# A change to a kernel

A Trainium2 kernel in raw Bass. Each change is traced through the code before it is run; then its result is given, and at the end why.

## The inputs

From the reference program:

~~~python
D_MODEL = 1024
BATCH = 1
SEQ = 256
DEPTH = 1
GRID_W = 64
NA_HEADS = 8
NA_HEAD_DIM = 64
NA_WIN_ROWS_MAX = 8
NA_WIN_COLS = 16
NA_WIDTH = NA_HEADS * NA_HEAD_DIM
MLA_HEADS = 8
MLA_Q_RANK = 256
MLA_KV_RANK = 128
MLA_NOPE_DIM = 64
MLA_ROPE_DIM = 32
MLA_V_DIM = 64
MLA_QK_DIM = MLA_NOPE_DIM + MLA_ROPE_DIM
MLA_WIDTH = MLA_HEADS * MLA_V_DIM
ROPE_THETA = 10000.0
ATTN_BLOCK = 128
IN_SPLITS = (NA_WIDTH, NA_WIDTH, NA_WIDTH, MLA_Q_RANK, MLA_KV_RANK, MLA_ROPE_DIM, D_MODEL, D_MODEL)
IN_COLS = 3 * NA_WIDTH + MLA_Q_RANK + MLA_KV_RANK + MLA_ROPE_DIM + 2 * D_MODEL
N_EXPERTS = 64
TOP_K = 8
N_GROUPS = 8
TOPK_GROUPS = 4
EXPERT_FF = 256
SHARED_FF = 256
ROUTED_SCALE = 2.5
MOE_CHUNK = 128
EPS = 1e-6
NEG_BIG = -1e30
DEPTH_2 = 2
CTX_LEN = 256
CHUNK = 128
A_HEADS = 4
A_HEAD_DIM = 128
A_W = A_HEADS * A_HEAD_DIM
B_GROUPS = 4
B_GROUP_DIM = 128
B_W = B_GROUPS * B_GROUP_DIM
AB_IN = 3 * A_W + 2 * B_W
AB_OUT = A_W + B_W
C_HEADS = 16
C_KV_HEADS = 4
C_HEAD_DIM = 64
def setup_inputs(seed=0):
    out = dict(first_inputs(seed))
    for name, value in second_inputs(seed + 1).items():
        if name != "x":
            out[name + "_2"] = value
    return out
def setup_inputs(seed=0):
    import zlib
    import numpy as np
    out = dict(_drawn_inputs(seed))
    spreads = {}
    factors = {'g_norm1': 8.0,
     'g_na_q': 8.0,
     'g_na_k': 8.0,
     'na_rpb': 8.0,
     'g_q_lat': 8.0,
     'w_uq': 3.748,
     'g_kv_lat': 8.0,
     'g_mla_q': 8.0,
     'g_mla_k': 8.0,
     'ctx_2': 4.189,
     'norm_g_2': 7.477,
     'ada_b_2': 3.0,
     'v_norm_g_2': 8.0,
     'spatial_b_2': 8.0,
     'sink_logit_2': 8.0,
     'final_g_2': 2.884}
    for name, (base, spread) in spreads.items():
        noise = np.random.default_rng([zlib.crc32(name.encode()), seed]).standard_normal(out[name].shape)
        drawn = base * np.exp(spread * noise) if base else spread * noise
        out[name] = __import__('jax').numpy.asarray(drawn.astype(out[name].dtype))
    for name, factor in factors.items():
        out[name] = (out[name] * factor).astype(out[name].dtype)
    return out
~~~

## The kernel

This version passes the check below. Parts that the changes do not touch are left out, as marked.

~~~python
from contextlib import ExitStack
import numpy as np
import concourse.bass as bass
from concourse import mybir
ALU = mybir.AluOpType
ACT = mybir.ActivationFunctionType
F32 = mybir.dt.float32
BF16 = mybir.dt.bfloat16
F32R = mybir.dt.float32r
I32 = mybir.dt.int32
U32 = mybir.dt.uint32
AXX = mybir.AxisListType.X
P = 128
D = 1024
KT = D // P
T = 256
TT = T // P
E = 64
# ... lines 19 to 21 left out
FF = 256
# ... lines 23 to 29 stand in the diff
NONE = ROUNDS * E
GSTEP = 3 * (E + 1) + 1
# ... lines 32 to 48 left out
def slots_of(kind):
    at, out = 0, []
    for w, g, place in PARTS[kind]:
        out.append((g, place, at, w))
        at += w
    return out
# ... lines 55 to 71 stand in the diff
C2_WIDTHS = dict(dft_c=256, dft_l=4 * 256, cos2=256, sin2=256, wmask=2 * 512)
V_WIDTHS = dict(c=8, c2=16, b_ada=48, g1=8, gq=1, gk=1, gql=2, gkv=1, gmq=1, gmk=1, g2=8, ng2=16,
                b2=48, vg=4, fg=8, ebias=64, sink=16)
def offsets(widths):
    at, out = 0, {}
# ... lines 77 to 81 left out
C2_AT, C2_W = offsets(C2_WIDTHS)
V_AT, V_W = offsets(V_WIDTHS)
V_EARLY, C_EARLY = V_AT["g1"][1], C_AT["bones"][1]
def build(nc, x_d, ctx_d, consts_d, consts2_d, vecs_d, pos_d, rpb_d, spat_d, router_d, slabs_d, exp_d, out_d):
    with ExitStack() as ctx:
        def sb(name, shape, dt=F32):
            return ctx.enter_context(nc.sbuf_tensor(name, shape, dt))
        sems = {}
        def S(name):
            if name not in sems:
                sems[name] = ctx.enter_context(nc.semaphore(name))
            return sems[name]
        ring = sb("ring", [P, RING, SLAB])
# ... lines 95 to 102 left out
        mod1 = sb("mod1", [P, 48])
        mod2 = sb("mod2", [P, 48, 2])
# ... lines 105 to 121 stand in the diff
            return src[:, lo + a:(hi if b is None else lo + b)]
# ... lines 123 to 150 stand in the diff
        hid = ar(5760, 256)
        aT = ar(6016, 256, 2, 128)
# ... lines 153 to 172 stand in the diff
            return (hT[:, 4 + i % 4, 0:T], y_c[:, 4 + i % 4, :], y_c[:, i % 4, :], hT[:, 4 + i % 4, 0:T])[i // 4]
        small2 = pr[:, :, :].rearrange("p a b -> p (a b)")
        posx = small2[:, 0:2 * NONE + 2].rearrange("p (a b) -> p a b", a=2)
        gates = small2[:, 514:642].rearrange("p (a b) -> p a b", a=2)
        ranked = small2[:, 642:770].rearrange("p (a b) -> p a b", a=2)
# ... lines 178 to 183 left out
        first2 = small2[:, 966:970].rearrange("p (a b) -> p a b", a=2)
        count_rank = small2[0:1, 970:1034]
        order = small2[0:1, 1034:1034 + E + 1].bitcast(I32)
# ... lines 187 to 194 left out
        lg = small[:, 0:128].rearrange("p (a b) -> p a b", a=2)
# ... lines 196 to 203 left out
        rep = small[:, 704:832].rearrange("p (a b) -> p a b", a=2)
# ... lines 205 to 233 stand in the diff
        psum_done = [S(f"psum_done{b}") for b in range(8)]
# ... lines 235 to 239 left out
        def done(eng, name):
            b, n = place[name]
            eng.wait_ge(psum_done[b], n + 1)
        def bk(name):
            return bank[place[name][0]]
        def emptied(ins, name):
            ins.then_inc(psum_done[place[name][0]], 1)
# ... lines 247 to 251 left out
        slab_end = []
# ... lines 253 to 260 left out
        def c_head(h):
            b, g = 64 * (h % 2), h // 8
            return dict(q=lambda t: q2[b:b + 64, h // 2, t * P:(t + 1) * P], k=[k2[b:b + 64, g, :]],
                        v=lambda j: v2[:, j, 128 * g + b:128 * g + b + 64], o=b)
# ... lines 265 to 275 stand in the diff
        SIDE_SUMS = {1: range(0, 4), 2: range(4, 6), 3: range(6, 8), 5: range(8, 10), 6: range(10, 12)}
        side_slabs = []
        ADA_BATCHES = {1: ("ada1", 8, 16), 2: ("ada2", 0, 12), 3: ("ada2", 12, 12)}
# ... lines 279 to 294 left out
        def _(pe):
            mmul = nc.tensor.matmul
            def open_group(name, b):
                if uses[b]:
                    pe.wait_ge(psum_done[b], uses[b])
                place[name] = (b, uses[b])
                uses[b] += 1
# ... lines 302 to 314 stand in the diff
                batch, r = ada_batch(which, j)
# ... lines 316 to 319 left out
                at = 15 - r if which == "ada1" else 22 - 2 * r
# ... lines 321 to 359 left out
            def two_sums(tag, name, b, side=0):
                o = open_group(name, b)
                lo, hi = T * side, T * side + T
# ... lines 363 to 370 left out
            def t_half(name, n, t, side, ready=None):
                lo, hi = T * side, T * side + T
# ... lines 373 to 678 left out
            for k in range(KT):
                h_tile("h2", k)
                lo = 64 * (k % 2)
# ... lines 682 to 699 left out
            t_tiles("shg", ("shg", 0), 2, [0, 7], 256)
            pe.wait_ge(S("mask"), 1)
# ... lines 702 to 706 left out
            mmul(o[:, 128:192], ones[:], mask[:, 1, :], start=False, stop=True)
            mmul(o[0:64, 192:193], mask[:, 0, :], ones[:, 0:1], start=True, stop=False)
# ... lines 709 to 743 stand in the diff
                open_group(("sums", b), b)
# ... lines 745 to 752 left out
            def scatter(m, last=False):
                done(pe, ("y", m, 0))
                done(pe, ("y", m, 1))
                for b in range(4):
                    for q in range(2):
                        mm = mmul(bank[b][:, :], selT[:, b // 2, :], yhalf[:, q, 512 * (b % 2):512 * (b % 2) + 512],
                                  start=m == 0 and q == 0, stop=last and q == 1)
# ... lines 760 to 773 stand in the diff
                n = held["oab"]
                o = open_group(("oabc", d), b)
                for j, k in enumerate((4, 5, 6, 7, 0, 1, 2, 3)):
                    if d == 0:
                        if k >= 4:
                            done(pe, ("fbc", k - 4))
                        else:
                            pe.wait_ge(S("y_c"), k + 1)
                    mm = mmul(o[:, 0:T], eight(n)[:, k, P * (d % 2):P * (d % 2) + P], y_c[:, k, :], start=(j == 0), stop=(j == KT - 1))
# ... lines 783 to 807 stand in the diff
                elif kind == "v":
# ... lines 809 to 825 left out
                else:
                    pe.wait_ge(S("vc_norm"), 2)
                    for t in range(TT):
                        mm = mmul(o[:, P * t:P * t + P], vtok_c[:, t, P * i:P * i + P], spat[:, i, :], start=True, stop=True)
# ... lines 830 to 835 stand in the diff
# ... lines 836 to 838 left out
                for half in range(2):
# ... lines 840 to 862 left out
                    else:
# ... lines 864 to 870 stand in the diff
# ... lines 871 to 901 left out
            def more_tokens(m):
                def arrived(j, u):
                    pe.wait_ge(S("more_in"), 192 * m + 192)
                    return ring[:, (len(slabs) + UN * j + u) % RING, :].rearrange("p (k c) -> p k c", c=512)
                pe.wait_ge(S("more_on_vector"), 7 * m + 1)
                for half in range(2):
                    if half:
# ... lines 909 to 917 stand in the diff
                        mm = mmul(bank[6][64 * u:64 * u + 64, 0:3], chosen[0][:, t, 64 * u:64 * u + 64], gnow[:, t, u, :], start=(t == 0), stop=(t == 1))
# ... lines 919 to 959 left out
            for g in range(4):
                done(pe, ("sums", g))
                o = open_group(("ac", g), (5, 6, 7, 0)[g])
                for k in range(4):
                    at = 512 * (g % 2) + P * k
# ... lines 965 to 971 left out
                tok_tiles(f"vab{s}", ("ab", s), 2, [6, 7], ready="h3" if s == 0 else None)
# ... lines 973 to 998 left out
            for i in range(16):
                if i % 2 == 0:
                    _, n = take_slab(("ab", 2 + i // 2))
# ... lines 1002 to 1034 left out
                tok_tile(("v2", t), cv, t, 1 + t)
# ... lines 1036 to 1039 left out
                tok_tile(("v2", t), cv, t, 3 + t)
# ... lines 1041 to 1147 left out
        def _(pool):
# ... lines 1149 to 1158 left out
            for h in range(8):
# ... lines 1160 to 1169 left out
                for t in range(TT):
# ... lines 1171 to 1174 left out
                    g.tensor_tensor(bmask[:, h % 2, 256 * t:256 * t + 256].rearrange("p (a b) -> p a b", a=4),
                                    rev, mb, ALU.add).then_inc(S("bias_made"), 1)
            def partial_sums(tag, side=0):
                lo, hi = T * side, T * side + T
                for k in range(1, KT - 1):
# ... lines 1180 to 1182 left out
                    g.tensor_tensor(hT[:, 0, lo:hi], hT[:, 0, lo:hi], hT[:, k, lo:hi], ALU.add).then_inc(S(tag + "_part"), 1)
            partial_sums("sq3c", side=1)
            pool.wait_ge(S("rstd_c"), 1)
            for k in range(KT):
# ... lines 1187 to 1194 stand in the diff
            partial_sums("sq4")
            full(pool, ("k2", 1))
            for k in range(KT):
                g.tensor_scalar(gdiag[:, k, :], cc("ident"), vv("fg", k, k + 1), None, ALU.mult).then_inc(S("gain_diag"), 1)
            partial_sums("sq5")
        @block.scalar
        def _(act):
            a = nc.scalar
            steps = [0]
            def link(ins):
                steps[0] += 1
                ins.then_inc(S("act_step"), 1)
                act.wait_ge(S("act_step"), steps[0])
# ... lines 1208 to 1222 left out
            def root(n, src, tag, cols, parts=P):
                act.wait_ge(S(tag + "_ms"), n)
                a.activation(src[0:parts, 0:cols], src[0:parts, 0:cols], ACT.Sqrt).then_inc(S(tag + "_rt"), 1)
# ... lines 1226 to 1242 left out
            for r in range(2):
                src = bass.AP(rpb_d.tensor, (5 - r) * 31 - 48, [[1, 64], [15 * 31, 8], [1, RUN]])
                act.dma_start(braw[64 * r:64 * r + 64, :, :], src).then_inc(S("bias_in"), 16)
            for s in range(4):
                for t in range(2):
# ... lines 1248 to 1251 left out
                    a.activation(sqt[:, j % 2, 0:256], bk((f"qk{s}", t))[:, 0:256], ACT.Square).then_inc(S("sq_qk"), 1)
# ... lines 1253 to 1255 left out
            a.activation(rope_c[0:96, :], angles[0:96, 4, :], ACT.Sin).then_inc(S("rope_tab"), 1)
# ... lines 1257 to 1269 left out
            emptied(a.copy(lat[:, 3, :], bk("krot4")[:, 0:256]), "krot4")
# ... lines 1271 to 1278 stand in the diff
                    full(act, (f"gt{s}", t))
# ... lines 1280 to 1310 left out
            def exponents(kind, i):
                nk = KINDS[kind][2]
                for h in (2 * i, 2 * i + 1):
# ... lines 1314 to 1318 left out
                    for t in range(TT):
                        o = probs(kind, h)[:, nk * t:nk * t + nk]
                        src = bk((kind, "s", h))[:, 256 * t:256 * t + 256] if kind == "mla" else o
# ... lines 1322 to 1335 left out
            for p in range(8):
                turned(*EARLY[p])
                if p < 6:
# ... lines 1339 to 1344 stand in the diff
                square("sq3c", k, side=1)
            root(1, rstd[:, T:2 * T], "n3c", T)
# ... lines 1347 to 1353 left out
            full(act, "rtT")
# ... lines 1355 to 1388 stand in the diff
                elif kind == "v":
                    full(act, name)
                    emptied(a.copy(vtok_c[:, i % 2, 256 * (i // 2):256 * (i // 2) + 256], bk(name)[:, 0:256]), name)
                elif kind == "fa":
# ... lines 1393 to 1402 stand in the diff
                for c in range(2):
                    full(act, ("y", m, c))
                    a.copy(yhalf[:, 0, 512 * c:512 * c + 512], bk(("y", m, c))[:, :]).then_inc(S("y1_made"), 1)
# ... lines 1406 to 1408 left out
            def more_tokens(m):
                for half in range(2):
                    act.wait_ge(S("more_on_tensor"), 7 * m + (half + 1))
                    a.copy(xg[:, 4 * half:4 * half + 4, :].rearrange("p a b -> p (a b)"), bank[4][:, :]).then_inc(S("more_on_scalar"), 1)
                act.wait_ge(S("more_on_tensor"), 7 * m + 4)
                a.activation(sgt, bank[5][:, 0:FF], ACT.Silu).then_inc(S("more_on_scalar"), 1)
                for c in range(2):
                    act.wait_ge(S("more_on_tensor"), 7 * m + (c + 6))
                    a.copy(yparts_more[:, 0, 512 * c:512 * c + 512], bank[6 + c][:, :]).then_inc(S("more_on_scalar"), 1)
                act.wait_ge(S("more_on_vector"), 7 * m + 6)
                a.copy(yparts_more[:, 1, :], yrest).then_inc(S("more_on_scalar"), 1)
# ... lines 1420 to 1446 left out
            for i in range(16):
                at = (12, 4, 0, 8)[i // 4] + i % 4
# ... lines 1449 to 1510 left out
        def _(dve):
# ... lines 1512 to 1514 left out
            def link(ins):
                steps[0] += 1
                ins.then_inc(S("dve_step"), 1)
                dve.wait_ge(S("dve_step"), steps[0])
            def signal(name):
                signals[0] += 1
                v.tensor_copy(mark[0:1, signals[0]:signals[0] + 1], mark[0:1, 0:1]).then_inc(S(name), 1)
            def bc(ap, *dims):
                return bass.AP(ap.tensor, ap.offset, [list(ap.ap[0])] + [list(d) for d in dims])
            def ada(batch):
# ... lines 1525 to 1534 left out
                which, lo, count = ADA_BATCHES[batch]
# ... lines 1536 to 1587 left out
            def weigh_slab(i):
                n = side_slabs[i]
                dve.wait_ge(slab_in[n % RING], 16 * loads[n])
                w = ring[:, n % RING, :].rearrange("p (k c) -> p k c", k=8)
                at = side_sums[:, i, :]
# ... lines 1593 to 1610 left out
            emptied(v.tensor_scalar(stat[:, 256:512], bk("sum_kvl")[:, 0:256], 1.0 / 128, EPS, ALU.mult, ALU.add), "sum_kvl")
# ... lines 1612 to 1618 stand in the diff
                done(dve, ("ql", t))
# ... lines 1620 to 1623 left out
                                   op0=ALU.mult, op1=ALU.mult).then_inc(S("kvn"), 1)
# ... lines 1625 to 1631 stand in the diff
                done(dve, (f"qk{j // 2}", j % 2))
# ... lines 1633 to 1648 left out
            for gg in range(4):
                done(dve, ("uq", gg))
                q = qm[64:96, 2 * gg:2 * gg + 2, :].rearrange("p a b -> p (a b)")
                v.stream_shuffle(out=turned(gg), in_=q, mask=HALVES).then_inc(S("q_turned"), 1)
# ... lines 1653 to 1749 left out
            def residual(name, d, lo, hi, gate, src=None):
                at = xT[:, lo // T, d, lo % T:lo % T + hi - lo]
# ... lines 1752 to 1762 left out
            for k in range(KT):
# ... lines 1764 to 1775 stand in the diff
            link(v.tensor_tensor(sel, lg, bc(vv("ebias"), [0, 2], [1, 64]), ALU.add))
# ... lines 1777 to 1801 left out
                last = v.match_replace(out=rep[:, t, :], in_to_replace=top[:, t, :], in_values=sel[:, t, :], imm_value=-3e38)
# ... lines 1803 to 1820 stand in the diff
            v.tensor_tensor(key_row, bk("pos")[0:64, 128:192], cc("by_row")[0:64, :], ALU.add)
            emptied(v.scalar_tensor_tensor(out=pos1, in0=bk("pos")[:, 0:128].rearrange("p (a b) -> p a b", a=2), scalar=1.0,
                                           in1=mask, op0=ALU.add, op1=ALU.mult), "pos")
# ... lines 1824 to 1826 left out
            v.tensor_scalar(perm, cc("iota", 0, 64)[0:64, :], rank_col, None, ALU.is_equal).then_inc(S("perm_made"), 1)
# ... lines 1828 to 1852 stand in the diff
# ... lines 1853 to 1857 left out
                emptied(v.tensor_tensor(shu[:, t, :], bk(("shu", t))[:, 0:256], shg[:, t, :], ALU.mult), ("shu", t))
# ... lines 1859 to 1870 left out
# ... lines 1871 to 1878 stand in the diff
                    context_residual(i)
                elif kind == "fb":
                    full(dve, ("fbc", i))
                    done(dve, ("zc", 4 + i))
                    emptied(v.tensor_tensor(y_c[:, 4 + i, :], y_c[:, 4 + i, :], bk(("fbc", i))[:, 0:T], ALU.mult), ("fbc", i))
                elif kind == "sp":
                    full(dve, ("spc", i))
                    t1 = smt_c[:, i % 2, :]
                    emptied(v.scalar_tensor_tensor(out=t1.rearrange("p (a b) -> p a b", a=2),
                                                   in0=bk(("spc", i))[:, 0:T].rearrange("p (a b) -> p a b", a=2), scalar=vv("vg", i, i + 1),
                                                   in1=bc(spat_bias[:, P * i:P * i + P], [0, 2], [1, P]), op0=ALU.mult, op1=ALU.add), ("spc", i))
                    done(dve, ("spc", i))
                    done(dve, ("zc", 8 + i))
                    done(dve, ("zc", 12 + i))
                    link(v.tensor_tensor(t1, t1, z_c(12 + i), ALU.mult))
                    v.tensor_tensor(y_c[:, i, :], y_c[:, i, :], t1, ALU.mult).then_inc(S("y_c"), 1)
            def context_moments():
# ... lines 1896 to 1900 left out
                v.tensor_scalar(bn_c[:, :, 13], bn_c[:, :, 13], EPS, None, ALU.add).then_inc(S("vc_ms"), 1)
            def context_norm():
                dve.wait_ge(S("vc_rt"), 1)
                link(v.reciprocal(bn_c[:, :, 13], bn_c[:, :, 13]))
                for t in range(TT):
                    v.tensor_scalar(vtok_c[:, t, :], vtok_c[:, t, :], bn_c[:, t, 12:13], bn_c[:, t, 13:14],
                                    ALU.subtract, ALU.mult).then_inc(S("vc_norm"), 1)
# ... lines 1908 to 1920 stand in the diff
# ... lines 1921 to 1958 left out
            def more_tokens(m):
                dve.wait_ge(S("more_done"), m + 1)
# ... lines 1961 to 1967 stand in the diff
                dve.wait_ge(S("more_on_tensor"), 7 * m + 3)
                v.tensor_reduce(gcol, bank[6][:, 0:3], AXX, ALU.add).then_inc(S("more_on_vector"), 1)
# ... lines 1970 to 1975 left out
                v.tensor_copy(selT_more[:, :, :].rearrange("p a b -> p (a b)"), bank[6][:, 2 * P:4 * P]).then_inc(S("more_on_vector"), 1)
                for c in range(2):
                    dve.wait_ge(S("more_on_scalar"), 6 * m + (c + 4))
                    v.tensor_tensor(yrest[:, 512 * c:512 * c + 512], bank[6 + c][:, :], yparts_more[:, 0, 512 * c:512 * c + 512],
                                    ALU.subtract).then_inc(S("more_on_vector"), 1)
                dve.wait_ge(S("more_on_vector"), 7 * m + 6)
                dve.wait_ge(S("more_on_scalar"), 6 * m + 6)
                v.tensor_tensor(yparts_more[:, 2, :], yrest, yparts_more[:, 1, :], ALU.subtract).then_inc(S("more_on_vector"), 1)
# ... lines 1984 to 2029 left out
                emptied(v.tensor_tensor(zT[:, 4 + g, 0:T], zT[:, 4 + g, 0:T], bk(("fb", g))[:, 0:T], ALU.mult), ("fb", g))
# ... lines 2031 to 2113 left out
def shape_constants():
    c, c2 = np.zeros((P, C_W), np.float64), np.zeros((P, C2_W), np.float64)
    def put(name, a):
        to, (lo, hi) = (c, C_AT[name]) if name in C_AT else (c2, C2_AT[name])
# ... lines 2118 to 2125 left out
    put("iota", np.tile(np.arange(P), (P, 1)))
# ... lines 2127 to 2131 left out
    lt = np.stack([np.cos(angl), np.sin(angl)], 1) * norm
# ... lines 2133 to 2150 left out
    for kind, ranks_of in UNITS:
        for g, _, _, n_slots in slots_of(kind):
# ... lines 2153 to 2159 left out
def kernel(**inputs):
# ... lines 2161 to 2175 left out
    order = np.array([8 * (j // 8) + 4 * (j % 2) + (j % 8) // 2 for j in range(16)])
# ... lines 2177 to 2187 left out
    ab = x["w_in_ab_2"][0]
    ab = np.concatenate([ab[:, 512:1024], ab[:, 1536:2048], ab[:, 2048:2560], ab[:, :512], ab[:, 1024:1536]], 1)
# ... lines 2190 to 2193 left out
    part = dict(ada1=slab8(x["w_ada"][0]), ada2=np.concatenate([slab8(x["ada_w_2"][0]), slab8(x["ada_w_2"][1])]),
# ... lines 2195 to 2197 left out
                shg=slab8(x["w_sh_gate"][0]), shu=slab8(x["w_sh_up"][0]), shd=slabk(x["w_sh_down"][0], 2),
                ab=slab8(ab), oab=slab8(x["w_out_ab_2"][0]), cin=slab8(cin), oc=slab8(oc))
# ... lines 2200 to 2207 left out
    arrays = dict(
        x=by_feature(x["x"][0]), ctx=by_feature(x["ctx_2"][0]), consts=consts, consts2=consts2, vecs=vecs, positions=np.broadcast_to(x["positions"], (96, T)),
        rpb=x["na_rpb"][0][:, :, ::-1],
# ... lines 2211 to 2217 stand in the diff
    r = run(nc, [arrays], core_ids=[0])
    return r.results[0]["out"].reshape(1, T, D)
~~~

## The check

Each version is built for the chip and then run in the instruction-level simulator with its race detector on. The run must end, and the outputs must be finite and agree with the reference within bounds. A version can fail by a data race, a semaphore race, a deadlock, NaN or inf, wrong values, a read of memory that it has not written, or a refusal by the build. The simulator fills memory that was never written with NaN and refuses most reads of bytes that still belong to an earlier tile.

## Change 1, to the kernel above

~~~diff
--- before.py
+++ after.py
@@ -23,7 +23,7 @@
 SLOTS = 64
 ROUNDS = T // SLOTS
 SLAB = 2048
-RING = 9
+RING = 11
 WHOLE = "--- --W WW- W-W --W WW- W-W --W WWW W-W WWW W-W WWW WW- W-W --W WWW WW- W-- --W WWW WW- WW- W--".split()
 UN = 2
 MORE = 32
@@ -55,17 +55,19 @@
 UNITS = units()
 UNIT_OF = {r: m for m, (_, ranks_of) in enumerate(UNITS) for r in ranks_of}
 LAST = len(UNITS) - 1
-CONTEXT = ([("z", 0), ("z", 1), ("z", 4), ("z", 5), ("fa", 0), ("fb", 0), ("fa", 1), ("fb", 1)]
-           + [("z", 2), ("z", 3), ("z", 6), ("z", 7), ("fa", 2), ("fb", 2), ("fa", 3), ("fb", 3)]
-           + [("v", 0), ("v", 1), ("v", 2), ("v", 3), ("z", 8), ("z", 9), ("z", 12), ("z", 13), ("sp", 0), ("sp", 1)]
-           + [("z", 10), ("z", 11), ("z", 14), ("z", 15), ("sp", 2), ("sp", 3), ("fold", 0), ("fold", 1)]
-           + [("o", d) for d in range(4)])
-AFTER_HALF = {(1 + n // 2, n % 2): step for n, step in enumerate(CONTEXT) if step != ("fold", 1)}
-V_UNIT = 1 + CONTEXT.index(("v", 3)) // 2
+CONTEXT = """z4 z5 z0 z1 fa0 fb0 fa1 fb1 z2 z3 z6 z7 fa2 fb2 fa3 fb3 v0 v1 v2 v3
+z8 z9 z12 z13 sp0 sp1 z10 z11 z14 z15 sp2 sp3 fold0 - o0 o1 o2 o3""".split()
+def step_of(word):
+    kind = word.rstrip("0123456789")
+    return kind, int(word[len(kind):])
+AFTER_HALF = {(n // 2, n % 2): [step_of(word)] for n, word in enumerate(CONTEXT) if word != "-"}
+V_UNIT = next(m for (m, _), steps in AFTER_HALF.items() if ("v", 3) in steps)
 EPS = 1e-6
 NEG = -1e30
 TWO_PI = 2 * np.pi
 RUN = 5 * 31 + 64
+ARENA = 14848
+FRONT = 4096
 HALVES = [(r + 16) % 32 for r in range(32)]
 C_WIDTHS = dict(fold=32, bones=P, fold64=64, ident=P, tri=P, iota=P, namask=64, invf=1, gtri=64,
                 codes=NONE, caps=NONE, by_row=E, by_col=1, expert=1)
@@ -105,17 +107,32 @@
         gs = sb("gs", [P, 8, 2])
         ones = sb("ones", [P, P])
         rstd = sb("rstd", [P, 512])
-        stat = sb("stat", [P, 512])
-        arena = sb("arena", [P, 17632])
-        yhalf = sb("yhalf", [P, 2, 1024], F32R)
-        selT = sb("selT", [P, 2, P], F32R)
-        def ar(at, n, *dims, parts=P, lo=0):
-            v = arena[lo:lo + parts, at:at + n]
+        arena = sb("arena", [P, ARENA - FRONT])
+        def cut(room, at, n, dims, parts=P):
+            v = room[0:parts, at:at + n]
             if len(dims) == 2:
                 v = v.rearrange("p (a b) -> p a b", a=dims[0])
             if len(dims) == 3:
                 v = v.rearrange("p (a b c) -> p a b c", a=dims[0], b=dims[1])
             return v
+        def ar(at, n, *dims, parts=P):
+            return cut(arena, at - FRONT, n, dims, parts)
+        with nc.sbuf_tensor("early_room", [P, FRONT + 512 + 8 * RUN + 1024], F32) as early_room:
+            def early(at, n, *dims):
+                return cut(early_room, at, n, dims)
+            stat = early(FRONT, 512)
+            braw = early(FRONT + 512, 8 * RUN, 8, RUN)
+            bmask = early(FRONT + 512 + 8 * RUN, 1024, 2, 512)
+            wr = early(FRONT + 512, 512, 8, 64)
+        with nc.sbuf_tensor("hparts", [P, 2, 2, 1024], F32R) as hparts:
+            pass
+        late_room = sb("late_room", [P, FRONT])
+        def late(at, n, *dims):
+            return cut(late_room, at, n, dims)
+        chosen_r = sb("chosen_r", [P, 2, 2, P], F32R)
+        yhalf = sb("yhalf", [P, 2, 1024], F32R)
+        selT = sb("selT", [P, 2, P], F32R)
+        sb("rest_of_early_room", [P, 8 * RUN + 1536 - 2816])
         def cc(name, a=0, b=None):
             src, at = (cs, C_AT) if name in C_AT else (cs2, C2_AT)
             lo, hi = at[name]
@@ -123,28 +140,24 @@
         def vv(name, a=0, b=None):
             lo, hi = V_AT[name]
             return ve[:, lo + a:(hi if b is None else lo + b)]
-        qk = ar(0, 2048, 8, 256)
-        vna = ar(2048, 1024, 2, 512)
-        lat = ar(3072, 1024, 4, 256)
+        qk = early(0, 2048, 8, 256)
+        vna = early(2048, 1024, 2, 512)
+        lat = early(3072, 1024, 4, 256)
         sgate = ar(4096, 4096, 16, 256)
         qm = ar(8192, 2048, 8, 256)
         km = ar(10240, 2048, 8, 256)
         vm = ar(12288, 1024, 2, 512)
         yT = qk
-        angles = ar(3072, 5 * 256, 5, 256)
+        angles = ar(8192, 5 * 256, 5, 256)
         side_sums = ar(5120, 3072, 12, 256)
         merged = qm
         sqt = ar(13312, 1024, 2, 512)
-        braw = ar(14336, 8 * RUN, 8, RUN)
-        bmask = ar(16096, 1024, 2, 512)
-        rope_c = ar(17120, 256)
-        rope_s = ar(17376, 256)
+        rope_c = ar(14336, 256)
+        rope_s = ar(14592, 256)
         pr = sb("pr", [P, 2, 1024])
         pT = sb("pT", [P, 2, 1024])
         att = sb("att", [P, 4, 8])
         small = pT[:, :, :].rearrange("p a b -> p (a b)")
-        hbf = arena[:, 0:3072].bitcast(BF16).rearrange("p (q t d) -> p q t d", q=3, t=2)
-        htok = ar(3072, 1024, 2, 512)
         xg = ar(4096, 8 * 2 * SLOTS, 8, 2 * SLOTS)
         chosen = [ar(5120 + 128 * n, 128).bitcast(BF16).rearrange("p (t s) -> p t s", t=2) for n in range(2)]
         sgt = ar(5504, 256)
@@ -153,20 +166,20 @@
         identb = ar(6400, 64).bitcast(BF16)
         gcol = ar(6464, 1)
         gnow = ar(6468, 6).bitcast(BF16).rearrange("p (t u q) -> p t u q", t=2, u=2)
-        yrest = ar(6480, 1024)
-        gat3 = ar(11088, GSTEP).bitcast(BF16)
+        yrest = ar(9952, 1024)
+        gat3 = ar(9552, GSTEP).bitcast(BF16)
         g3 = gat3[:, 0:2 * GSTEP].rearrange("p (t c) -> p t c", t=2)
-        by_expert = ar(11474, 512, parts=64)
+        by_expert = ar(9940, 512, parts=64)
         yparts_more = ar(7504, 1536).bitcast(BF16).rearrange("p (q d) -> p q d", q=3)
         selT_more = ar(9040, 128).bitcast(BF16).rearrange("p (t s) -> p t s", t=2)
         acc = ar(7504, 2 * 1024, 2, 1024)
         first_slab = ar(7504, SLAB, 8, 256)
-        shg = ar(12352, 512, 2, 256)
-        shu = ar(12864, 512, 2, 256)
+        shg = ar(10484, 512, 2, 256)
+        shu = ar(6480, 512, 2, 256)
         y_c = pT[:, :, :].rearrange("p a (b t) -> p (a b) t", t=256)
-        vtok_c = ar(3072, 1024, 2, 512)
-        smt_c = ar(12352, 512, 2, 256)
-        bn_c = ar(11986, 32, 2, 16)
+        vtok_c = ar(7504, 1024, 2, 512)
+        smt_c = ar(10484, 512, 2, 256)
+        bn_c = ar(10452, 32, 2, 16)
         def fa_c(n):
             return hT[:, 2 * (n % 2):2 * (n % 2) + 2, 0:T]
         def z_c(i):
@@ -205,29 +218,28 @@
         mask = small[:, 832:960].rearrange("p (a b) -> p a b", a=2)
         pos1 = small[:, 1224:1352].rearrange("p (a b) -> p a b", a=2)
         den = small[:, 1480:1484]
-        wr = sb("wr", [P, 8, 64])
         mark = sb("mark", [1, 32])
         gqs = att[:, 3, 6:7]
         mark2 = sb("mark2", [1, 1])
         last_ms = sb("last_ms", [P, 3])
         rq = sb("rq", [P, 33])
         rtS = small2[:, 1600:1856]
-        zT = ar(0, 8192, 16, 512)
-        vtok = ar(8192, 2048, 4, 512)
-        fa = ar(10240, 1024, 2, 512)
-        smt = ar(11264, 1024, 2, 512)
-        cs2 = ar(13376, C2_W + 512)
+        zT = late(0, 4096, 16, 256)
+        vtok = ar(4096, 1024, 2, 512)
+        fa = ar(5120, 1024, 2, 512)
+        smt = ar(6144, 512, 2, 256)
+        bn = ar(6656, 32, 2, 16)
+        cs2 = ar(11008, C2_W + 512)
         spat_bias = cs2[:, C2_W:C2_W + 512]
-        spat = ar(13376 + C2_W + 512, 512, 4, 128)
-        bn = ar(12800, 64, 4, 16)
-        q2 = ar(0, 2048, 8, 256)
-        g2s = ar(2048, 2048, 8, 256)
+        spat = ar(11008 + C2_W + 512, 512, 4, 128)
+        q2 = late(0, 2048, 8, 256)
+        g2s = late(2048, 2048, 8, 256)
         k2 = ar(4096, 1024, 2, 512)
         v2 = ar(5120, 1024, 4, 256)
         o2 = ar(6144, 2048, 8, 256)
         rt1 = ar(8192, 1024, 4, 256)
         rt2 = ar(9216, 1024, 4, 256)
-        outs = ar(0, 2048, 2, 1024)
+        outs = late(0, 2048, 2, 1024)
         gdiag = hT[:, :, T:T + P]
         bank = [ctx.enter_context(nc.psum_tensor(f"bank{b}", [P, 512], F32)) for b in range(8)]
         psum_full = [S(f"psum_full{b}") for b in range(8)]
@@ -265,11 +277,11 @@
         KINDS = dict(na=(8, na_head, 256), mla=(8, mla_head, 256), c=(16, c_head, 512))
         def probs(kind, h):
             if kind == "c":
-                return ar(9216 + 1024 * (h % 4), 1024)
+                return ar(8192 + 1024 * (h % 4), 1024)
             return pr[:, (h % 4) // 2, 512 * (h % 2):512 * (h % 2) + 512]
         def turned_at(kind, h):
             if kind == "c":
-                return pT[:, h % 2, :] if h % 4 < 2 else ar((8192, 13632)[h % 2], 1024)
+                return (pT if h % 4 < 2 else pr)[:, h % 2, :]
             return pT[:, h % 2, 512 * (h % 4 // 2):512 * (h % 4 // 2) + 512]
         GATE_FILL = [[("ada1", 8)], [], [("ada1", 21)], [("ada1", 22)], [], [], [], [("ada1", 23)]]
         SIDE = list(range(9, 21))
@@ -302,13 +314,18 @@
                 return bank[b]
             def close_group(ins, name):
                 ins.then_inc(psum_full[place[name][0]], 1)
-            def take_slab(src):
+            def ask(src):
                 n = len(slabs)
                 slabs.append(src)
                 slab_end.append(None)
                 loads.append(1 + sum(m % RING == n % RING for m in range(n)))
+                return n
+            def arrived(n):
                 pe.wait_ge(slab_in[n % RING], 16 * loads[n])
-                return ring[:, n % RING, :], n
+                return ring[:, n % RING, :]
+            def take_slab(src):
+                n = ask(src)
+                return arrived(n), n
             def ada_slab(which, j):
                 w, n = take_slab((which, j))
                 w = w.rearrange("p (k c) -> p k c", k=8)
@@ -709,35 +726,39 @@
             mm = mmul(o[0:64, 192:193], mask[:, 1, :], ones[:, 0:1], start=False, stop=True)
             close_group(mm, "pos")
             _, nu = take_slab(("shu", 0))
-            def shu_tile(t, b):
-                o = open_group(("shu", t), b)
-                for k in range(KT):
+            def shu_part(t, b, ks):
+                o = open_group(("shu", t), b) if ks[0] == 0 else bk(("shu", t))
+                for k in ks:
                     mm = mmul(o[:, 0:256], eight(nu)[:, k, t * P:(t + 1) * P], hT[:, k, 0:256], start=(k == 0), stop=(k == KT - 1))
-                close_group(mm, ("shu", t))
-            shu_tile(0, 6)
+                if ks[-1] == KT - 1:
+                    close_group(mm, ("shu", t))
+            shu_part(0, 6, range(0, 5))
             pe.wait_ge(S("perm_made"), 1)
-            o = open_group("order", 3)
+            o = open_group("order", 7)
             mmul(o[0:1, 0:64], cc("expert")[0:64, :], perm, start=True, stop=True)
             close_group(mmul(o[0:1, 64:128], count_col, perm, start=True, stop=True), "order")
+            shu_part(0, 6, range(5, KT))
+            shu_part(1, 5, range(KT))
+            slab_end[nu] = ("shu", 1)
             pe.wait_ge(S("gates_made"), 1)
-            done(pe, "pos")
             o = open_group("by_expert", 2)
             for t in range(TT):
                 nc.tensor.transpose(o[0:64, P * t:P * t + P], pos1[:, t, :], cc("ident"))
             for t in range(TT):
                 mm = nc.tensor.transpose(o[0:64, 256 + P * t:256 + P * t + P], gates[:, t, :], cc("ident"))
             close_group(mm, "by_expert")
-            shu_tile(1, 1)
-            slab_end[nu] = ("shu", 1)
             def gather(m, half):
                 o = open_group(("xg", m, half), 4)
                 if half == 0:
                     pe.wait_ge(S("chosen_made"), m + 1)
+                if m == 0:
+                    done(pe, ("tk", half))
+                    done(pe, ("tk", 2 + half))
                 for d in range(4 * half, 4 * half + 4):
                     for t in range(TT):
-                        for q in range(3):
-                            mm = mmul(o[:, P * (d % 4):P * (d % 4) + P], hbf[:, q, t, P * d:P * d + P],
-                                      chosen[m % 2][:, t, :], start=(t == 0 and q == 0), stop=(t == 1 and q == 2))
+                        for q in range(2):
+                            mm = mmul(o[:, P * (d % 4):P * (d % 4) + P], hparts[:, q, t, P * d:P * d + P],
+                                      chosen_r[:, m % 2, t, :], start=(t == 0 and q == 0), stop=(t == 1 and q == 1))
                 close_group(mm, ("xg", m, half))
             gather(0, 0)
             for b in range(4):
@@ -760,14 +781,20 @@
                     if last:
                         close_group(mm, ("sums", b))
             def expert_slabs(m, j):
-                got = [take_slab(("exp", r, j)) for r in UNITS[m][1]]
+                if m == 0:
+                    if j == 0:
+                        first_ones.extend(ask(("exp", r, i)) for i in range(3) for r in UNITS[0][1])
+                        held["ahead"] = ask(("ab", 4))
+                    got = [(arrived(n), n) for n in first_ones[2 * j:2 * j + 2]]
+                else:
+                    got = [take_slab(("exp", r, j)) for r in UNITS[m][1]]
                 return [w.rearrange("p (k c) -> p k c", c=512) for w, _ in got], [n for _, n in got]
             def second_halves(ns):
                 for n in ns:
                     if halved(slabs[n]):
                         before = sum(halved(slabs[i]) for i in range(n % RING, n, RING))
                         pe.wait_ge(second_in[n % RING], 16 * before + 16)
-            held = {}
+            held, first_ones = {}, []
             def oabc(d, b):
                 if d % 2 == 0:
                     held["oab"] = take_slab(("oab", d // 2))[1]
@@ -783,25 +810,25 @@
                 close_group(mm, ("oabc", d))
                 if d % 2:
                     slab_end[n] = ("oabc", d)
-            def context_step(m, half):
-                if (m, half) not in AFTER_HALF:
-                    return
-                kind, i = AFTER_HALF[m, half]
+            def context_step(kind, i, b):
                 if kind == "fold":
                     ada_fold(3)
                     return
                 if kind == "o":
-                    oabc(i, 7)
+                    oabc(i, b)
                     return
-                o = open_group((kind + "c", i), 7)
+                o = open_group((kind + "c", i), b)
                 if kind == "z":
                     if i == 0:
                         pe.wait_ge(S("first_in"), 16)
+                    elif i == 4:
+                        held[kind] = held["ahead"]
+                        arrived(held[kind])
                     elif i % 2 == 0:
                         held[kind] = take_slab(("ab", 2 + i // 2))[1]
                     w = first_slab if i < 2 else eight(held[kind])
                     for k in range(KT):
-                        if i == 0:
+                        if i == 4:
                             h_tile("h3c", k)
                         mm = mmul(o[:, 0:T], w[:, k, P * (i % 2):P * (i % 2) + P], hT[:, k, T:2 * T],
                                   start=(k == 0), stop=(k == KT - 1))
@@ -830,6 +857,9 @@
                 close_group(mm, (kind + "c", i))
                 if kind in ("z", "v") and i % 2 and (kind, i) != ("z", 1):
                     slab_end[held[kind]] = (kind + "c", i)
+            def context_steps(m, half):
+                for n, (kind, i) in enumerate(AFTER_HALF.get((m, half), [])):
+                    context_step(kind, i, 7 - n % 2)
             def unit(m):
                 kind, ranks_of = UNITS[m]
                 parts = slots_of(kind)
@@ -864,7 +894,7 @@
                         close_group(mm, ("gu", m))
                         for n in ns:
                             slab_end[n] = ("gu", m)
-                    context_step(m, half)
+                    context_steps(m, half)
                 if m < LAST:
                     gather(m + 1, 0)
                 if m:
@@ -909,9 +939,9 @@
                         pe.wait_ge(S("more_on_scalar"), 6 * m + 1)
                     for d in range(4 * half, 4 * half + 4):
                         for t in range(TT):
-                            for q in range(3):
-                                mm = mmul(bank[4][:, P * (d % 4):P * (d % 4) + P], hbf[:, q, t, P * d:P * d + P],
-                                          chosen[0][:, t, :], start=(t == 0 and q == 0), stop=(t == 1 and q == 2))
+                            for q in range(2):
+                                mm = mmul(bank[4][:, P * (d % 4):P * (d % 4) + P], hparts[:, q, t, P * d:P * d + P],
+                                          chosen_r[:, 0, t, :], start=(t == 0 and q == 0), stop=(t == 1 and q == 1))
                     mm.then_inc(S("more_on_tensor"), 1)
                 for t in range(TT):
                     for u in range(UN):
@@ -1187,8 +1217,8 @@
                 g.tensor_tensor(hT[:, k, T:2 * T], xT[:, 1, k, :], rstd[:, T:2 * T], ALU.mult).then_inc(S("h3c_scaled"), 1)
             partial_sums("sq2")
             g.memset(posx, -1.0).then_inc(S("moe_cleared"), 1)
+            pool.wait_ge(S("x1"), 1)
             g.memset(gat3[:, 0:2 * GSTEP], 0.0).then_inc(S("moe_cleared"), 1)
-            pool.wait_ge(S("x1"), 1)
             pool.dma_start(cs2, consts2_d).then_inc(S("const2_in"), 16)
             pool.dma_start(spat, spat_d).then_inc(S("const2_in"), 16)
             partial_sums("sq4c", side=1)
@@ -1271,8 +1301,7 @@
             full(act, "krot")
             emptied(a.copy(lat[64:96, 3, :], bk("krot")[64:96, 0:256]), "krot")
             root(1, stat, "lt", 512)
-            root(1, pr[:, :, :].rearrange("p a b -> p (a b)"), "qk", 2048)
-            act.dma_start(wr[:], router_d).then_inc(S("router_in"), 16)
+            root(2, pr[:, :, :].rearrange("p a b -> p (a b)"), "lt", 2048)
             act.dma_start(xT[:, 1, :, :], ctx_d).then_inc(S("ctx_in"), 16)
             def gate_tiles(s):
                 for t in range(2):
@@ -1339,6 +1368,8 @@
                     exponents(*EARLY[p + 2])
                 if p == 3:
                     ada_quarters(2)
+                    act.wait_ge(S("bias_made"), 2 * 8)
+                    act.dma_start(wr, router_d).then_inc(S("router_in"), 16)
             act.wait_ge(S("ctx_in"), 16)
             act.wait_ge(S("m_ready"), 4)
             for k in range(KT):
@@ -1355,34 +1386,26 @@
             emptied(a.copy(rtS, bk("rtT")[:, 0:256]), "rtT")
             def first_part(gg):
                 full(act, ("tk", gg))
-                a.copy(hbf[:, 0, gg // 2, 512 * (gg % 2):512 * (gg % 2) + 512], bk(("tk", gg))[:, :]).then_inc(S("part_a"), 1)
-            def second_part(gg):
-                act.wait_ge(S("rest_a"), gg + 1)
-                a.copy(hbf[:, 1, gg // 2, 512 * (gg % 2):512 * (gg % 2) + 512], htok[:, gg % 2, :]).then_inc(S("part_b"), 1)
+                a.copy(hparts[:, 0, gg // 2, 512 * (gg % 2):512 * (gg % 2) + 512], bk(("tk", gg))[:, :]).then_inc(S("part_a"), 1)
             first_part(0)
             first_part(1)
             full(act, "rt")
             emptied(a.activation(small[:, 0:128], bk("rt")[:, 0:128], ACT.Sigmoid), "rt")
             ada_quarters(3)
-            second_part(0)
-            second_part(1)
             first_part(2)
             first_part(3)
             for k in range(KT):
                 act.wait_ge(S("h3c_scaled"), k + 1)
                 v = hT[:, k, T:2 * T]
                 a.activation(v, v, ACT.Identity, bias=mod2[:, k, 1:2], scale=gs[:, k, 1:2]).then_inc(S("h3c"), 1)
-            second_part(2)
-            second_part(3)
             for t in range(2):
                 full(act, ("shg", t))
                 emptied(a.activation(shg[:, t, :], bk(("shg", t))[:, 0:256], ACT.Silu), ("shg", t))
             def gathered(m, half):
                 full(act, ("xg", m, half))
                 emptied(a.copy(xg[:, 4 * half:4 * half + 4, :].rearrange("p a b -> p (a b)"), bk(("xg", m, half))[:, :]), ("xg", m, half))
-            def context_out(m, half):
-                kind, i = AFTER_HALF.get((m, half), (None, 0))
-                name = (kind, i) if kind is None else (kind + "c", i)
+            def context_out(kind, i):
+                name = (kind + "c", i)
                 if kind == "z":
                     full(act, name)
                     emptied(a.activation(z_c(i), bk(name)[:, 0:T], ACT.Silu if i // 4 in (1, 3) else ACT.Copy), name)
@@ -1393,10 +1416,12 @@
                     full(act, name)
                     emptied(a.copy(fa_c(i), bk(name)[:, :].rearrange("p (a b) -> p a b", a=2)), name)
             def unit(m):
-                context_out(m, 0)
+                for step in AFTER_HALF.get((m, 0), []):
+                    context_out(*step)
                 full(act, ("gu", m))
                 a.activation(sgt, bk(("gu", m))[:, 0:FF], ACT.Silu).then_inc(S("silu_made"), 1)
-                context_out(m, 1)
+                for step in AFTER_HALF.get((m, 1), []):
+                    context_out(*step)
                 if m < LAST:
                     gathered(m + 1, 0)
                     gathered(m + 1, 1)
@@ -1612,7 +1637,7 @@
             done(dve, "sum_kvl")
             done(dve, "sum_ql")
             signal("lt_ms")
-            signal("qk_ms")
+            signal("lt_ms")
             dve.wait_ge(S("lt_rt"), 1)
             link(v.reciprocal(stat[:, :], stat[:, :]))
             for t in range(2):
@@ -1625,7 +1650,7 @@
             link(v.tensor_scalar(gqs, vv("gq"), 0.125, None, ALU.mult))
             for i in (8, 9):
                 weigh_slab(i)
-            dve.wait_ge(S("qk_rt"), 1)
+            dve.wait_ge(S("lt_rt"), 2)
             prf = pr[:, :, :].rearrange("p a b -> p (a b)")
             link(v.reciprocal(prf, prf))
             for j in range(8):
@@ -1764,12 +1789,8 @@
                 scale("h2", k)
             def rest_of(gg):
                 dve.wait_ge(S("part_a"), gg + 1)
-                v.tensor_tensor(htok[:, gg % 2, :], bk(("tk", gg))[:, :], hbf[:, 0, gg // 2, 512 * (gg % 2):512 * (gg % 2) + 512],
-                                ALU.subtract).then_inc(S("rest_a"), 1)
-            def third_part(gg):
-                dve.wait_ge(S("part_b"), gg + 1)
-                at = hbf[:, :, gg // 2, 512 * (gg % 2):512 * (gg % 2) + 512]
-                emptied(v.tensor_tensor(at[:, 2, :], htok[:, gg % 2, :], at[:, 1, :], ALU.subtract), ("tk", gg))
+                at = hparts[:, :, gg // 2, 512 * (gg % 2):512 * (gg % 2) + 512]
+                emptied(v.tensor_tensor(at[:, 1, :], bk(("tk", gg))[:, :], at[:, 0, :].bitcast(F32), ALU.subtract), ("tk", gg))
             rest_of(0)
             rest_of(1)
             done(dve, "rt")
@@ -1803,18 +1824,8 @@
             link(last)
             v.tensor_tensor(mask, rep, sel, ALU.not_equal).then_inc(S("mask"), 1)
             dve.wait_ge(S("mask"), 1)
-            link(v.tensor_tensor(gates, lg, mask, ALU.mult))
-            link(v.tensor_reduce(den[:, 2:4], gates, AXX, ALU.add))
-            link(v.reciprocal(den[:, 2:4], den[:, 2:4]))
-            for t in range(TT):
-                last = v.tensor_scalar(gates[:, t, :], gates[:, t, :], den[:, 2 + t:3 + t], 2.5, ALU.mult, ALU.mult)
-            last.then_inc(S("gates_made"), 1)
-            for gg in range(2):
-                third_part(gg)
-                done(dve, ("tk", gg))
-                rest_of(gg + 2)
-            third_part(2)
-            third_part(3)
+            link(v.memset(order[0:1, E:E + 1], 0))
+            v.tensor_tensor(gates, lg, mask, ALU.mult)
             full(dve, "pos")
             v.tensor_copy(count_col, bk("pos")[0:64, 192:193])
             v.tensor_tensor(key_col, bk("pos")[0:64, 192:193], cc("by_col")[0:64, :], ALU.add)
@@ -1828,25 +1839,30 @@
             link(v.tensor_scalar(first2, pos1[:, :, 0:2], -1.0, None, ALU.add))
             def choose(m):
                 kind, ranks_of = UNITS[m]
-                if kind == "X":
-                    for r, at, n_slots in ((ranks_of[0], 0, 96), (ranks_of[1], 96, 32)):
-                        src = ranked[:, :, r:r + 1]
-                        last = v.tensor_tensor(chosen[m % 2][:, :, at:at + n_slots], bc(cc("iota"), [0, 2], [1, n_slots]),
-                                               bc(src, [src.ap[1][0], 2], [0, n_slots]), ALU.is_equal)
-                else:
-                    G = len(ranks_of)
-                    W = P // G
-                    src = ranked[:, :, ranks_of[0]:ranks_of[0] + G] if m else first2
-                    last = v.tensor_tensor(chosen[m % 2].rearrange("p t (g w) -> p t g w", g=G), bc(cc("iota"), [0, 2], [0, G], [1, W]),
-                                           bc(src, [src.ap[1][0], 2], [1, G], [0, W]), ALU.is_equal)
+                for to in (chosen[m % 2], chosen_r[:, m % 2]):
+                    if kind == "X":
+                        for r, at, n_slots in ((ranks_of[0], 0, 96), (ranks_of[1], 96, 32)):
+                            src = ranked[:, :, r:r + 1]
+                            last = v.tensor_tensor(to[:, :, at:at + n_slots], bc(cc("iota"), [0, 2], [1, n_slots]),
+                                                   bc(src, [src.ap[1][0], 2], [0, n_slots]), ALU.is_equal)
+                    else:
+                        G = len(ranks_of)
+                        W = P // G
+                        src = ranked[:, :, ranks_of[0]:ranks_of[0] + G] if m else first2
+                        last = v.tensor_tensor(to.rearrange("p t (g w) -> p t g w", g=G), bc(cc("iota"), [0, 2], [0, G], [1, W]),
+                                               bc(src, [src.ap[1][0], 2], [1, G], [0, W]), ALU.is_equal)
                 last.then_inc(S("chosen_made"), 1)
             choose(0)
             full(dve, "order")
-            link(v.memset(order[0:1, E:E + 1], 0))
-            v.tensor_copy(order[0:1, 0:E], bk("order")[0:1, 0:64])
+            v.tensor_copy(order[0:1, 0:E], bk("order")[0:1, 0:64]).then_inc(S("ordered"), 1)
             emptied(v.tensor_copy(count_rank, bk("order")[0:1, 64:128]), "order")
-            done(dve, "order")
-            signal("ordered")
+            rest_of(2)
+            rest_of(3)
+            link(v.tensor_reduce(den[:, 2:4], gates, AXX, ALU.add))
+            link(v.reciprocal(den[:, 2:4], den[:, 2:4]))
+            for t in range(TT):
+                last = v.tensor_scalar(gates[:, t, :], gates[:, t, :], den[:, 2 + t:3 + t], 2.5, ALU.mult, ALU.mult)
+            last.then_inc(S("gates_made"), 1)
             full(dve, "by_expert")
             emptied(v.tensor_copy(by_expert, bk("by_expert")[0:64, :]), "by_expert")
             v.tensor_copy(identb, cc("ident")).then_inc(S("ident_made"), 1)
@@ -1871,8 +1887,7 @@
             def context_residual(d):
                 full(dve, ("oabc", d))
                 emptied(residual(("oabc", d), d, T, 2 * T, mod2[:, 16 + d, 1:2]), ("oabc", d))
-            def context_out(m, half):
-                kind, i = AFTER_HALF.get((m, half), (None, 0))
+            def context_out(kind, i):
                 if kind == "fold":
                     ada(3)
                 elif kind == "o":
@@ -1908,13 +1923,15 @@
             def unit(m):
                 full(dve, ("gate", m))
                 emptied(v.tensor_reduce(gcol, bk(("gate", m))[:, 0:3], AXX, ALU.add), ("gate", m))
-                context_out(m, 0)
+                for step in AFTER_HALF.get((m, 0), []):
+                    context_out(*step)
                 full(dve, ("gu", m))
                 dve.wait_ge(S("silu_made"), m + 1)
                 done(dve, ("gate", m))
                 emptied(v.scalar_tensor_tensor(out=hid, in0=bk(("gu", m))[:, FF:2 * FF], scalar=gcol, in1=sgt,
                                                op0=ALU.mult, op1=ALU.mult), ("gu", m))
-                context_out(m, 1)
+                for step in AFTER_HALF.get((m, 1), []):
+                    context_out(*step)
                 if m == V_UNIT + 1:
                     context_norm()
                 full(dve, ("x", m))
@@ -1961,7 +1978,8 @@
                 for u in range(UN):
                     code = dve.value_load(codes[0:1, bass.ds(UN * m + u, 1)], min_val=0, max_val=NONE)
                     for t in range(TT):
-                        v.tensor_scalar(chosen[0][:, t, SLOTS * u:SLOTS * u + SLOTS], cc("iota", 0, SLOTS), posx[:, t, bass.ds(code, 1)], None, ALU.is_equal)
+                        for to in (chosen[0], chosen_r[:, 0]):
+                            v.tensor_scalar(to[:, t, SLOTS * u:SLOTS * u + SLOTS], cc("iota", 0, SLOTS), posx[:, t, bass.ds(code, 1)], None, ALU.is_equal)
                     r = dve.value_load(ranks[0:1, bass.ds(UN * m + u, 1)], min_val=0, max_val=E)
                     last = v.tensor_copy(gnow[:, :, u, :], g3[:, :, bass.ds(r * 3, 3)])
                 last.then_inc(S("more_on_vector"), 1)
@@ -2211,7 +2229,7 @@
         spatial=x["spatial_w_2"][0].transpose(2, 0, 1), router=x["w_router"][0].reshape(8, P, E).transpose(1, 0, 2),
         stream=stream, experts=experts)
     arrays = {k: np.ascontiguousarray(v) for k, v in arrays.items()}
-    nc = bacc.Bacc("TRN2", target_bir_lowering=False, num_devices=1, dynamic_dma_scratch_size=4096)
+    nc = bacc.Bacc("TRN2", target_bir_lowering=False, num_devices=1, dynamic_dma_scratch_size=2048)
     t = {k: nc.dram_tensor(k, v.shape, mybir.dt.from_np(v.dtype), kind="ExternalInput").ap() for k, v in arrays.items()}
     out = nc.dram_tensor("out", (TT, P, D), F32, kind="ExternalOutput").ap()
     build(nc, t["x"], t["ctx"], t["consts"], t["consts2"], t["vecs"], t["positions"], t["rpb"], t["spatial"], t["router"], t["stream"], t["experts"], out)
~~~

### Trace

1. The diff, in order.
- Constants: `RING` 9 to 11. `CONTEXT` becomes words, starts at unit 0 and puts z4, z5 ahead of z0, z1. `ARENA` and `FRONT` are new.
- Allocation: `early_room`, `hparts` and `late_room` reuse one address range, followed by `chosen_r`, `yhalf`, `selT` and a filler. `stat`, `braw`, `bmask` and `wr` become early views.
- Views: `angles`, `rope_*`, `yrest`, `gat3`, `by_expert`, `shg`, `shu`, `vtok_c`, `smt_c`, `bn_c`, `zT`, `cs2`, `spat`, `q2`, `outs` and the c-attention buffers move.
- PE: `ask`/`arrived`; `shu` split; `order` in bank 7, `shu` 1 in bank 5; gather with two F32R parts; unit 0's slabs asked ahead.
- Pool: the `gat3` memset goes behind `x1`.
- ACT: `qk` root merged into `lt`; router DMA later; `second_part` gone.
- DVE: `third_part` gone, gates normalised later, `ordered` on the copy, `choose` writes two copies.
- Build: DMA scratch 4096 to 2048.

2. Address reuse. `8 * RUN` = 1752, so `early_room` is 4096+512+1752+1024 = 7384 words. The later tensors take 4096+512+2048+256+472 = 7384. If the allocator reuses the freed range, `hparts` and `late_room` cover early words 0..4096, `chosen_r` covers `stat`, and `yhalf` covers `braw` and `wr`. `hparts` is written after h2 exists, hence after `yT` was consumed by the projection. `yhalf` is first written in unit 0, after the router product read `wr`. `hparts` is last read by the gathers and `more_tokens`; `zT` follows those. Later uses of `stat`, if any, are left out.

3. Space. Removed: 17632+512+2048+256+512 = 20960 words. Added: 10752+7384 = 18136. The ring adds 4096 words. Net growth is 1272 words, 5088 bytes, less 2048 from the scratch if it is carved per partition. The printed large items (ring 90112, arena 43008, early range 29536, `pr` and `pT` 16384) plus `xT` and `hT` at about 16384 each, constants and small tensors come to about 221.7 KB. The Trainium skill gives 224 KiB active, 229376 bytes; less 2048 that is 227328. Some declarations are left out, so the total is not exact, but nothing printed exceeds the limit.

4. Arena bounds. The lowest `ar` offset is 4096, giving arena index 0. `C2_W` = 2816, so `cs2` is 11008..14336 and `spat` 14336..14848 = `ARENA`. `acc` ends at 9552, where `gat3` starts; 196 words end it at 9748. `by_expert` is 9940..10452, `bn_c` 10452..10484, `shg` 10484..10996, under `cs2`. `yrest` 9952..10976 crosses `by_expert`, `bn_c` and `smt_c`, but is written only in `more_tokens`, after the units. No overlap is live on the printed lines.

5. Does `gat3` at 9552 hit `merged` (8192..10240)? Yes, and its memset now follows `pool.wait_ge(S("x1"), 1)`, as do the DMAs into `cs2` and `spat` over `km`, `vm`, `sqt` and the ropes. The two `moe_cleared` increments keep their order.

6. `angles` at 8192 lies under `qm`. DVE waits `done(dve, ("uq", gg))` and then reads `qm`, so another engine likely drains uq; GpSimd cannot read PSUM, leaving ACT, which also issues the `Sin` reads.

7. `wr` over `braw`. The last `braw` read is in Pool's 8 by 2 bias loop, each with `then_inc(S("bias_made"), 1)`. ACT waits `2 * 8` and then starts the DMA. Could that wait hang at p == 3? ACT has issued exponents through `EARLY[5]`. If na and mla alternate, heads 0..5 have been consumed and both `bmask` slots can serve 6 and 7. `EARLY` is left out; no printed line shows a cycle.

8. `lt` twice. DVE signals `lt_ms` to 1 and then 2 after both `done` waits. ACT's roots wait for 1 and 2; DVE waits `lt_rt` 1 before `stat` and 2 before `pr`. One engine makes each increment, in order.

9. Banks before the units. `order` opens bank 7 and waits for shg 1, which ACT empties without needing `order`. shu 0 is accumulated over k 0..4, then 5..7, in bank 6 while the other matmuls go to bank 7, so no `first_mm` clears it. DVE runs pos, choose(0), order, `rest_of(2)`, `rest_of(3)`, gates. Could pos wait on the bank of tk 2 or 3 and close a cycle? pos's bank is left out. shu 1 in bank 5 comes after order's matmuls, and `by_expert` after `gates_made`, so neither can hold DVE up at order.

10. Dropped waits. `done(pe, "pos")` covered `pos1`. `gates_made` is now on a DVE instruction after the linked `first2`, which reads `pos1`, and after linked reduces, so `pos1` is complete. The unlinked `gates` product is followed by that link before the reduce. The `order` memset is linked before the copy that raises `ordered`, so all 65 entries stand. `count_rank` now finishes after `ordered`; its reader is left out.

11. Two parts. ACT rounds into part 0; DVE writes bank minus `at[:, 0, :].bitcast(F32)` into part 1 and empties tk. Both outputs and `chosen_r` are F32R, so both matmul operands agree. At m == 0, half 0 reads columns 0..511, which are gg 0 and 2, exactly `("tk", half)` and `("tk", 2 + half)`. Half 1 gives gg 1 and 3. `choose` writes `chosen` and then `chosen_r`, with the increment on the last write; `more_tokens` does so before the `gnow` increment. The VectorE subtraction has one PSUM input, which the Trainium skill allows.

12. Slabs ahead. Unit 0 asks for six expert slabs, i outer and r inner, so `first_ones[2*j:2*j+2]` is the pair for j. `ab` 4 is seventh, within 11 slots. z4 waits through `arrived`, h3c is checked at i == 4, and z5 closes the slab. z0 and z1 use `first_slab`; z2 takes `ab` 3. The middle step v3 is n = 19, unit 9, so `context_norm` falls in unit 10, before sp0 in unit 12. The last step o3 is n = 37, unit 18. Every list has one step, so all go to bank 7.

13. z4 and z5 early. `z_c(4)` is `pT` words 1024..1280 and `z_c(5)` 1280..1536, over `pos1` (1224..1352) and `den` (1480). Does ACT overwrite a live `pos1`? `first2` precedes `chosen_made`, and PE's transposes precede unit 0. `den` is finished before `gates_made`, for which PE waits. A further `pos1` read after `by_expert` could stand in the left-out DVE lines; none is printed.

14. c-attention. Probs at 8192..12288 reach `dft_c` and `dft_l`, which end at 12288, and leave `cos2`, `sin2` and `wmask`. They also cover `rt1` and `rt2`, whose last readers are left out.

15. No printed line yields a fault. The riskiest new access is ACT's z4/z5 write over `pos1`; the printed `pos1` readers are closed by `chosen_made` and PE order. The residual risk is a race or wait cycle in left-out lines. The forecast is a pass.

Verdict before the run: it passes the check (chance of passing: 66 in 100).

### Result

The version passed the check. It also gave the right result on a Trainium2 chip.

## Why change 1 passed

A near version failed with a data race:

~~~text
RaceCondition: Single-core race (core 0)
WRITE(pr) without proper synchronization with prior op WRITE(early_room) which is Pool instruction #15, but this WRITE is only synchronized with Pool instructions through #7.
Prior Instruction I-8161 :  PL TensorTensor out=[dt.float32@early_room_set+6872:[[7384, 128], [1, 256]]] in=[dt.float32@early_room_set+4952:[[7384, 128], [31, 4], [-1, 64]], dt.float32@cs_set+608:[[1315, 128], [0, 4], [1, 64]]] op=AluOpType.add  update:S[bias_made]++1
[cut]
~~~

From that version to this one:

~~~diff
--- before.py
+++ after.py
@@ -133,4 +133,5 @@
         yhalf = sb("yhalf", [P, 2, 1024], F32R)
         selT = sb("selT", [P, 2, P], F32R)
+        sb("rest_of_early_room", [P, 8 * RUN + 1536 - 2816])
         def cc(name, a=0, b=None):
             src, at = (cs, C_AT) if name in C_AT else (cs2, C2_AT)
~~~

The easiest break is the size match between `early_room` and the tensors that take over its addresses. With `RUN` = 219, `early_room` is 4096 + 512 + 1752 + 1024 = 7384 words. `late_room`, `chosen_r`, `yhalf` and `selT` take 4096 + 512 + 2048 + 256 = 6912. The line `sb("rest_of_early_room", [P, 8 * RUN + 1536 - 2816])` supplies the other 472, so `pr`, the next printed `sb`, begins past the early range.

The near version lacks that line. `pr` then most likely began at early word 6912. `bmask` starts at 6360, so its slot 1 starts at 6872. The message's Pool write covers words 6872 to 7127, which is `bmask[:, h % 2, ...]` with odd h and t = 0. Its words from 6912 on would be the first 216 of `pr`. The message names the pair: this Pool write, instruction #15, and a later write of `pr` ordered with Pool only through #7.

`pr` is in use while the bias is still being made (`root(2, pr...`, `probs`), so nothing should have to order those two. The filler is never accessed; its whole work is to keep `pr` out of those bytes. The rule comes from the message: overlapping writes by two engines need an ordering wait.

The trace in hindsight. Step 2 comes closest to deciding: it counts the filler's 472 words and the equality at 7384. It does not say what the filler keeps away, namely `pr`, and step 15 names another access as the riskiest. Step 2 also leaves `bmask` out of the reuse: `yhalf` covers its words 6360 to 6655, `selT` 6656 to 6911 and the filler the rest.

Steps 6, 7, 9, 13 and 14 lean on left-out lines: who empties uq, the order in `EARLY`, the bank of pos, further `pos1` readers and the readers of `rt1`. Step 4 does not test `vtok_c` against `acc`, both at 7504. The pass settles these doubts for the checker, and the run on the chip gave the right result.

To carry over. When a closed allocation's address range is reused by later tensors, add up both sides in words: any shortfall lets the next tensor, perhaps one already in use, start inside bytes the early views still write.
